# A change to a kernel

A Trainium2 kernel in raw Bass. Each change is traced through the code before it is run; then its result is given, and at the end why.

## The inputs

From the reference program:

~~~python
D_MODEL = 2048
BATCH = 1
SEQ = 256
DEPTH = 2
CHUNK = 64
Q_BLOCK = 128
N_MEM = 256
MAX_OFFSET = 4096
H_A = 4
DK_A = 64
DV_A = 2 * DK_A
H_B = 6
D_B = 128
FORGET_BIAS_CENTRE = 2.0
H_C = 6
Q_LORA = 512
KV_LORA = 256
D_NOPE = 64
D_ROPE = 32
DV_C = 128
ROPE_THETA = 10000.0
D_MIX = H_A * DV_A + H_B * D_B + H_C * DV_C
SPLIT_SIZES = (H_A * 2 * DK_A, H_A * 2 * DK_A, H_A * DV_A,
               H_B * D_B, H_B * D_B, H_B * D_B, H_B,
               Q_LORA, KV_LORA, D_ROPE)
D_IN = 2 * H_A * 2 * DK_A + H_A * DV_A + 3 * H_B * D_B + H_B + Q_LORA + KV_LORA + D_ROPE
N_BUCKETS = 32
MAX_DISTANCE = 512
H_X = 4
D_X = 128
D_FF = 4096
CONV_W = 3
EPS = 1e-6
NEG_INF = -1e30
kernel_name = "hymba_style_diff_fox_mla_streaming_trunk"
_drawn_inputs = setup_inputs
def setup_inputs(seed: int = 0) -> dict:
    key = jax.random.key(seed)
    ks = jax.random.split(key, 22)
    f32 = jnp.float32
    def nrm(k, shape, scale):
        return jax.random.normal(k, shape, f32) * scale
    def gain(k, shape):
        return 1.0 + 0.05 * jax.random.normal(k, shape, f32)
    x = nrm(ks[0], (BATCH, SEQ, D_MODEL), 1.0)
    mem = nrm(ks[1], (BATCH, N_MEM, D_MODEL), 1.0)
    offset = jax.random.randint(ks[2], (BATCH, 1), 0, MAX_OFFSET, dtype=jnp.int32)
    positions = offset + jnp.arange(SEQ, dtype=jnp.int32)[None, :]
    rel_bias = nrm(ks[3], (N_BUCKETS, H_A), 0.5)
    w_in = nrm(ks[4], (DEPTH, D_MODEL, D_IN), D_MODEL ** -0.5)
    b_forget = FORGET_BIAS_CENTRE + 0.5 * jax.random.normal(ks[5], (DEPTH, H_B), f32)
    lam = nrm(ks[6], (DEPTH, 4, DK_A), 0.1)
    q_norm = gain(ks[7], (DEPTH, Q_LORA))
    kv_norm = gain(ks[8], (DEPTH, KV_LORA))
    w_uq = nrm(ks[9], (DEPTH, Q_LORA, H_C * (D_NOPE + D_ROPE)), Q_LORA ** -0.5)
    w_ukv = nrm(ks[10], (DEPTH, KV_LORA, H_C * (D_NOPE + DV_C)), KV_LORA ** -0.5)
    head_norm = gain(ks[11], (DEPTH, D_MIX))
    w_out = nrm(ks[12], (DEPTH, D_MIX, D_MODEL), D_MIX ** -0.5)
    norm_gains = gain(ks[13], (DEPTH, 6, D_MODEL))
    mem_norm = gain(ks[14], (DEPTH, D_MODEL))
    wq_x = nrm(ks[15], (DEPTH, D_MODEL, H_X * D_X), D_MODEL ** -0.5)
    wkv_x = nrm(ks[16], (DEPTH, D_MODEL, 2 * H_X * D_X), D_MODEL ** -0.5)
    wo_x = nrm(ks[17], (DEPTH, H_X * D_X, D_MODEL), (H_X * D_X) ** -0.5)
    w_up = nrm(ks[18], (DEPTH, D_MODEL, 2 * D_FF), D_MODEL ** -0.5)
    conv_w = nrm(ks[19], (DEPTH, CONV_W, 2 * D_FF), CONV_W ** -0.5)
    conv_b = nrm(ks[20], (DEPTH, 2 * D_FF), 0.02)
    w_down = nrm(ks[21], (DEPTH, D_FF, D_MODEL), D_FF ** -0.5)
    return {"x": x, "mem": mem, "positions": positions, "rel_bias": rel_bias,
            "w_in": w_in, "b_forget": b_forget, "lam": lam, "q_norm": q_norm,
            "kv_norm": kv_norm, "w_uq": w_uq, "w_ukv": w_ukv, "head_norm": head_norm,
            "w_out": w_out, "norm_gains": norm_gains, "mem_norm": mem_norm,
            "wq_x": wq_x, "wkv_x": wkv_x, "wo_x": wo_x, "w_up": w_up,
            "conv_w": conv_w, "conv_b": conv_b, "w_down": w_down}
def setup_inputs(seed=0):
    import zlib
    import numpy as np
    out = dict(_drawn_inputs(seed))
    spreads = {}
    factors = {'conv_b': 2.82}
    for name, (base, spread) in spreads.items():
        noise = np.random.default_rng([zlib.crc32(name.encode()), seed]).standard_normal(out[name].shape)
        drawn = base * np.exp(spread * noise) if base else spread * noise
        out[name] = jnp.asarray(drawn.astype(out[name].dtype))
    for name, factor in factors.items():
        out[name] = (out[name] * factor).astype(out[name].dtype)
    return out
~~~

## The kernel

This version passes the check below. Parts that the changes do not touch are left out, as marked.

~~~python
from contextlib import ExitStack
import numpy as np
import concourse.bass as bass
from concourse import mybir
F32 = mybir.dt.float32
F32R = mybir.dt.float32r
BF16 = mybir.dt.bfloat16
I32 = mybir.dt.int32
ALU = mybir.AluOpType
ACT = mybir.ActivationFunctionType
AX = mybir.AxisListType.X
P = 128
D, SEQ, DEPTH = 2048, 256, 2
TB = SEQ // P
# ... lines 15 to 26 left out
SPL = 4
# ... lines 28 to 38 left out
P_OUT = N_IN
P_MEMK = P_OUT + 32
P_WQ = P_MEMK + 8
P_MEMV = P_WQ + 8
P_WO = P_MEMV + 8
P_UP = P_WO + 8
UPG = 16
# ... lines 46 to 52 stand in the diff
    for _g in (0, 1):
        for _j in PASS_HEAD:
# ... lines 55 to 61 stand in the diff
            else:
                DOWN_SPLITS.append(("N", _q, _j, 2 * _q + _g, len(DOWN_RAW)))
            DOWN_FREED.append(len(DOWN_SPLITS) - 1)
            DOWN_RAW.append((2 * _q + _g, _j))
# ... lines 66 to 72 stand in the diff
NSPLITS = P_DOWN + len(DOWN_SPLITS)
assert len(DOWN_RAW) == 64 and NSPLITS % SPL == 0
SEVEN_AT = [P_DOWN + i for i, s in enumerate(DOWN_SPLITS) if s[0] == "A"]
LAST_SEVEN = [P_DOWN + max(i for i, s in enumerate(DOWN_SPLITS) if s[0] == "C" and s[1] == q) for q in range(2)]
def down_end(k):
    return P_DOWN + max(i for i, s in enumerate(DOWN_SPLITS) if s[0] == "N" and s[3] == k)
assert NPIECES % RAW == 0 and all(p % RAW == 0 for p in (P_OUT, P_MEMK, P_WQ, P_MEMV, P_WO, P_UP, P_DOWN))
G_OUT = len(W_IN_GROUPS)
G_MEMK, G_WQ, G_MEMV, G_WO, G_DOWN, NGROUPS = G_OUT + 4, G_OUT + 6, G_OUT + 8, G_OUT + 9, G_OUT + 13, G_OUT + 17
# ... lines 82 to 87 left out
NCOL = CCONV + 16 * UPG
# ... lines 89 to 95 left out
C_FSGN = C_H1 + DEPTH * KC
# ... lines 97 to 105 left out
for _n in range(HEADS):
    for _j in jobs_of(_n):
        JOB[_j] = len(JOB)
# ... lines 109 to 144 left out
def layer_steps(layer):
    after = {}
# ... lines 147 to 150 left out
    for gi, (name, _, n, _, _) in enumerate(W_IN_GROUPS):
# ... lines 152 to 162 left out
    if layer == 0:
        for i, p in enumerate((24, 26, 28, 30, 32, 34)):
            at(p, ("ind", i))
            at(p + 3, ("bias", i))
        for i, p in enumerate((7, 12, 14, 19)):
# ... lines 168 to 173 left out
    for i, part in enumerate(("abs", "exp", "one", "ln", "log_f")):
# ... lines 175 to 237 left out
    for p in range(P_UP - 2):
# ... lines 239 to 243 left out
        steps.extend(sorted(after.get(p, []), key=lambda s: s[0] != "evac"))
# ... lines 245 to 249 left out
LAYER_STEPS = [layer_steps(layer) for layer in range(DEPTH)]
STEPS = LAYER_STEPS[-1]
def piece_group(p):
    for gi, (_, _, n, _, _) in enumerate(W_IN_GROUPS):
# ... lines 254 to 264 left out
def bank_items():
    items = []
    for layer in range(DEPTH):
# ... lines 268 to 275 left out
ITEM = {key: w for w, key in enumerate(bank_items())}
LAST_ITEMS = {(layer, b): max((w, key) for key, w in ITEM.items() if key[0] == layer and w % 4 == b)[1]
              for layer in range(DEPTH) for b in range(4)}
GROUP = {g[0]: i for i, g in enumerate(W_IN_GROUPS)}
GROUP_END = {}
_p = 0
for _i, _g in enumerate(W_IN_GROUPS):
    _p += _g[2]
    GROUP_END[_i] = _p
for _i in range(4):
    GROUP_END[G_OUT + _i] = P_OUT + OUT_ORDER.index((_i, 7)) + 1
    GROUP_END[G_WO + _i] = P_WO + 2 * (_i + 1)
    GROUP_END[G_DOWN + _i] = down_end(_i) + 1
for _i in range(2):
    GROUP_END[G_MEMK + _i] = P_MEMK + 4 * (_i + 1)
    GROUP_END[G_WQ + _i] = P_WQ + 4 * (_i + 1)
GROUP_END[G_MEMV] = P_MEMV + 8
T_GROUPS = [i for i, g in enumerate(W_IN_GROUPS) if g[1] == "T"] + [G_MEMK, G_MEMK + 1, G_WQ, G_WQ + 1]
# ... lines 294 to 296 left out
TSPLIT = {key: n for n, key in enumerate(k for k in ITEM if k[1][0] in TSPLITTED)}
class Steps:
    def __init__(self, eng, sem):
        self.eng, self.sem, self.n = eng, sem, 0
    def done(self, ins):
        ins.then_inc(self.sem, 1)
        self.n += 1
        self.eng.wait_ge(self.sem, self.n)
def build(nc, stream, x_in, x_t_in, mem_in, mem_t_in, pos_in, consts_in, cols_in, rows_in, lam_in, gains_in, out):
    with ExitStack() as ctx:
        def sem(name):
            return ctx.enter_context(nc.semaphore(name))
# ... lines 309 to 366 left out
        gain_f = sb("gain_f", [P, D], 176 * K)
        comb = sb("comb", [P, 2, 4, 2, P], 80 * K, F32R)
        psum_b = sb("psum_b", [P, 4, 512], 88 * K)
        m1_s = sb("m1_s", [P, 512], 189 * K)
        y_f = sb("y_f", [P, 8, TB, 256], 96 * K)
# ... lines 372 to 438 left out
        split_free = sem("split_free")
# ... lines 440 to 453 left out
        y_sq = sem("y_sq")
# ... lines 455 to 520 left out
        bias_out = sem("bias_out")
        bias_put = sem("bias_put")
        bias_got = sem("bias_got")
        comb_sum = sem("comb_sum")
        comb_hi = sem("comb_hi")
        comb_lo = sem("comb_lo")
        comb_put = sem("comb_put")
# ... lines 528 to 535 stand in the diff
            return acc_free[acc_slot(l, g)], (l * NGROUPS + g) // 2 + 2
        def item_read(l, item):
            w = ITEM[(l, item)]
            return bank_free[w % 4], w // 4 + 2
        def item_done(l, item):
            return bank_done, ITEM[(l, item)] + 1
        def x_block(l, k, i):
            return x_ready, l * 24 + (8 + 8 * k + i + 1)
        def last_square(l, k, tb):
            return y_sq, l * 24 + (15 if k == 1 else 23) + tb
# ... lines 546 to 549 left out
        def last_group(k):
            return G_WO + 3 if k == 1 else G_DOWN + 3
        def pieces_used(l, p):
            return split_free, l * NSPLITS + (SPL + p)
        def raw_done(l, p):
            if p < 0:
                return raw_done(l - 1, NPIECES + p)
# ... lines 557 to 562 stand in the diff
            return JOB[(n, 0)] % 3
        def acc(l, g, b):
            return ps[:, 2 * acc_slot(l, g) + b, :]
        def bank(l, item):
            return ps[:, 4 + ITEM[(l, item)] % 4, :]
        def tsplit_job(item, layer):
            kind, i = item
# ... lines 570 to 586 left out
        comb_hbm = nc.dram_tensor("comb_hbm", (DEPTH * COMBS, P, 4 * 2 * P), F32, kind="Internal").ap()
# ... lines 588 to 590 left out
        def _(sp):
# ... lines 592 to 612 left out
            for l in range(DEPTH):
# ... lines 614 to 619 left out
                with sp.Fori(l * rounds + narrow_rounds, l * rounds + P_DOWN // RAW + 1) as r:
                    for j in range(RAW):
                        sp.wait_ge(lo_ready, r * RAW + (l * (NSPLITS - NPIECES) + j + 1 - RAW))
                        sp.dma_start(raw[:, j, :], stream[r * RAW + j]).then_inc(landed[j], 16)
                def load_comb(n):
                    _, _, j, _, _ = DOWN_SPLITS[SEVEN_AT[n] - P_DOWN]
                    sp.wait_ge(*pieces_used(l, P_DOWN if n < 2 else SEVEN_AT[n - 2] + 4))
# ... lines 627 to 629 left out
                for p in range(P_DOWN + RAW, NPIECES):
                    sp.wait_ge(lo_ready, raw_done(l, p - RAW))
                    sp.dma_start(raw[:, p % RAW, :], stream[l * NPIECES + p]).then_inc(landed[p % RAW], 16)
                    for n, s in enumerate(SEVEN_AT):
                        if p == max(P_DOWN + RAW, P_DOWN + DOWN_SPLITS[s - P_DOWN][4] + 2):
                            load_comb(n)
            for tb in range(TB):
                for k, (b0, b1) in enumerate(OUT_BLOCKS):
# ... lines 638 to 642 left out
        def _(pe):
            pe.sem_inc(split_free, SPL)
# ... lines 645 to 657 left out
            for l in range(DEPTH):
# ... lines 659 to 667 left out
                def take_piece(p):
                    pe.wait_ge(lo_ready, l * NSPLITS + p + 1)
                def nat_mm(g, slot, c0, src, chunks, width, first, last, col=0, woff=0, tbs=range(TB)):
                    hi = w_hi[:, slot, woff:woff + len(chunks) * width].rearrange("p (c n) -> p c n", n=width)
                    lo = w_lo[:, slot, woff:woff + len(chunks) * width].rearrange("p (c n) -> p c n", n=width)
                    for j, c in enumerate(chunks):
                        f, e = first and j == 0, last and j == len(chunks) - 1
                        for tb in tbs:
                            dst = acc(l, g, tb)[:, col:col + width]
# ... lines 677 to 682 left out
                def t_mm(g, slot, src, chunks, first, last):
                    hi = w_hi[:, slot, :].rearrange("p (c n) -> p c n", n=256)
                    lo = w_lo[:, slot, :].rearrange("p (c n) -> p c n", n=256)
                    for j, c in enumerate(chunks):
                        f, e = first and j == 0, last and j == len(chunks) - 1
                        for nt in range(2):
                            pe.matmul(acc(l, g, nt), hi[:, j, nt * P:(nt + 1) * P], src[:, c, :, :],
                                      start=f, stop=False, skip_group_check=True)
                        for nt in range(2):
                            mm = pe.matmul(acc(l, g, nt)[:, SEQ:2 * SEQ], lo[:, j, nt * P:(nt + 1) * P], src[:, c, 0, :],
# ... lines 693 to 696 left out
                def first_chunk():
                    pe.wait_ge(half_hi, 1)
                    pe.wait_ge(x_t_hi, 1)
                    for tb in range(TB):
                        pe.matmul(acc(0, 0, tb), h_t[:, 0, 0, tb * P:(tb + 1) * P], w_hi[:, 0, 0:512],
                                  start=True, stop=False, skip_group_check=True)
                    pe.wait_ge(half_lo, 1)
                    for tb in range(TB):
                        pe.matmul(acc(0, 0, tb), h_t[:, 0, 0, tb * P:(tb + 1) * P], w_lo[:, 0, 0:512],
                                  start=False, stop=False, skip_group_check=True)
                    pe.wait_ge(x_t_done, 1)
                    for tb in range(TB):
                        pe.matmul(acc(0, 0, tb), h_t[:, 0, 1, tb * P:(tb + 1) * P], w_hi[:, 0, 0:512],
                                  start=False, stop=False, skip_group_check=True)
                def w_in_piece(p):
# ... lines 712 to 743 left out
                    mm.then_inc(split_free, 1)
                def up_piece(half, j, p, last_bank=None):
# ... lines 746 to 760 left out
                    mm.then_inc(split_free, 1)
                def up_first(p):
# ... lines 763 to 777 left out
                    mm.then_inc(split_free, 1)
                def piece(p):
                    if p < P_OUT:
                        w_in_piece(p)
                    elif p < P_MEMK:
# ... lines 783 to 787 left out
                        nat_mm(G_OUT + k, p % SPL, 0, o_t, HEAD_ORDER[2 * j:2 * j + 2], 512, j == 0, j == 7).then_inc(split_free, 1)
                    elif p < P_MEMV:
# ... lines 790 to 799 left out
                        t_mm(G_MEMK + k, p % SPL, src, range(4 * j, 4 * j + 4), j == 0, j == 3).then_inc(split_free, 1)
                    elif p < P_WO:
# ... lines 802 to 805 left out
                        if j < 7:
                            nat_mm(G_MEMV, p % SPL, 0, m_t, [2 * j, 2 * j + 1], 512, j == 0, False).then_inc(split_free, 1)
                        else:
                            nat_mm(G_MEMV, p % SPL, 0, m_t, [2 * j, 2 * j + 1], 512, False, True, tbs=(0,)).then_inc(memv_first, 1)
                            nat_mm(G_MEMV, p % SPL, 0, m_t, [2 * j, 2 * j + 1], 512, False, True, tbs=(1,)).then_inc(split_free, 1)
                    elif p < P_UP:
# ... lines 812 to 818 left out
                        nat_mm(G_WO + k, p % SPL, 0, xo_t, [2 * j + 1], 512, False, j == 1, woff=512).then_inc(split_free, 1)
                    else:
                        j = p - P_UP
                        if j == 0:
                            pe.wait_ge(*acc_read(l, G_WO + 2))
                            pe.wait_ge(up_free[0], l * (UPG // 2) + 1)
# ... lines 825 to 830 left out
                def wo_tile(j, tb):
# ... lines 832 to 836 left out
                    mm = nat_mm(G_WO + 3, p % SPL, 0, xo_t, [2 * j, 2 * j + 1], 512, j == 0, j == 1, tbs=(tb,))
                    if tb == 1:
                        mm.then_inc(split_free, 1)
                    elif j == 1:
                        mm.then_inc(wo_first, 1)
                def down_tile(g, p, j, tb):
                    take_piece(p)
                    mm = nat_mm(g, p % SPL, 0, act_t, [2 * j, 2 * j + 1], 512, False, j == 15, tbs=(tb,))
                    if tb == 1:
                        mm.then_inc(split_free, 1)
                    elif j == 15:
                        mm.then_inc(down_first, 1)
# ... lines 849 to 857 left out
                for step in LAYER_STEPS[l]:
# ... lines 859 to 868 left out
                    elif kind == "down":
                        down_tile(G_DOWN + 3 - NGROUPS, step[1], 16 + step[1], step[2])
# ... lines 871 to 886 left out
                    elif kind == "cq_tile":
                        j, tb = step[1:]
                        if j == 0 and tb == 0:
                            take_acc(0)
                            keep_ident(acc(l, 0, 0), BUSY_LAYER)
                        take_piece(j)
                        tile_ready((f"h1_{tb}", j))
                        mm = nat_mm(0, j % SPL, 0, h_t, [2 * j, 2 * j + 1], 512, j == 0, False, tbs=(tb,))
                        if tb == 1:
                            mm.then_inc(split_free, 1)
# ... lines 897 to 949 left out
                    elif kind == "latent_T":
                        pe.wait_ge(c_scaled, l + 1)
                        b = take_bank(step)
                        for kk, c in enumerate(LATENT_CHUNKS[step[1]]):
# ... lines 954 to 957 left out
                    elif kind == "latent_qk_T":
# ... lines 959 to 961 left out
                        for a, src in enumerate((q_nat, k_cat)):
# ... lines 963 to 971 left out
                    elif kind == "S":
# ... lines 973 to 982 left out
                        for job in jobs_of(step[1]):
                            b = take_bank(("S", job))
                            m = job[1]
                            for tb, (o, nk) in enumerate(((0, P), (P, SEQ))):
# ... lines 987 to 996 left out
                    elif kind == "T":
# ... lines 998 to 1004 left out
                        for t, o in enumerate((0, P, 2 * P)):
# ... lines 1006 to 1036 left out
                pe.wait_ge(up_free[1], l * (UPG // 2) + 1)
                for j in range(8):
                    up_piece(1, j, P_UP + 8 + j, last_bank=r_bank if j == 0 else None)
                pe.sem_inc(gate, 1)
                with pe.Fori(0, UPG // 2 - 1) as i:
                    for half in (0, 1):
                        pe.wait_ge(up_free[half], l * (UPG // 2) + i + 2)
# ... lines 1044 to 1050 left out
                def seven_products(s, q, j):
                    n = seven(s)
                    first, last = j == SEVEN[0], j == SEVEN[-1]
                    g0, g1 = G_DOWN + 2 * q, G_DOWN + 2 * q + 1
# ... lines 1055 to 1059 left out
                    product(acc(l, g0, 0), *a12, s % SPL, 512, False, False).then_inc(split_free, 1)
                    take_piece(s + 1)
                    pe.wait_ge(comb_got[n % 2], 16 * (l * len(SEVEN_AT) // 2 + n // 2 + 1))
                    product(acc(l, g1, 0), *s4, (s + 1) % SPL, 0, False, False).then_inc(split_free, 1)
                    take_piece(s + 2)
                    product(ps[:, 5, :], *s1, (s + 2) % SPL, 0, first, last)
                    product(ps[:, 6, :], *s3, (s + 2) % SPL, 512, first, last).then_inc(split_free, 1)
                    take_piece(s + 3)
                    product(ps[:, 7, :], *s2, (s + 3) % SPL, 0, first, last)
                    product(acc(l, g0, 1), *a22, (s + 3) % SPL, 512, False, False).then_inc(split_free, 1)
                pe.wait_ge(up_free[0], l * (UPG // 2) + UPG // 2 + 1)
                for i, (kind, q, j, k, _) in enumerate(DOWN_SPLITS):
                    s = P_DOWN + i
                    if kind == "A":
                        if s == SEVEN_AT[0]:
                            pe.wait_ge(up_free[1], l * (UPG // 2) + UPG // 2 + 1)
                        seven_products(s, q, j)
                    if kind != "N":
# ... lines 1078 to 1096 stand in the diff
                act.wait_ge(landed[rslot], landed_count)
                act.wait_ge(split_free, piece_count)
                act.activation(w_hi[:, slot, 0:width], raw[:, rslot, 0:width], ACT.Copy).then_inc(hi_ready, 1)
            act.dma_start(consts[:], consts_in).then_inc(first_here, 16)
            def hi_tile(dst, chunks, gains, b):
                for kk, c in enumerate(chunks):
# ... lines 1103 to 1105 left out
            def hi_half(dst, chunks, gains, b, tb):
                for kk, c in enumerate(chunks):
# ... lines 1108 to 1115 left out
            for p in range(SPL):
# ... lines 1117 to 1120 left out
                act.wait_ge(split_free, p + 1)
# ... lines 1122 to 1131 left out
            for l in range(DEPTH):
                def split(p):
                    split_hi(p % SPL, p % RAW, raw_landed(l, p)[1], l * NSPLITS + p + 1, piece_width(p))
                def split_down(s):
                    if s >= NSPLITS:
                        split_hi(s % SPL, (s - NSPLITS) % RAW, raw_landed(l + 1, s - NSPLITS)[1], l * NSPLITS + s + 1,
                                 piece_width(s - NSPLITS))
                        return
                    kind, q, j, _, i = DOWN_SPLITS[s - P_DOWN]
                    if kind in "NA":
                        split_hi(s % SPL, i % RAW, raw_landed(l, P_DOWN + i)[1], l * NSPLITS + s + 1)
                    elif kind == "D":
                        act.wait_ge(*raw_landed(l, P_DOWN + i))
                        act.wait_ge(split_free, l * NSPLITS + s + 1)
                        act.activation(w_hi[:, s % SPL, 0:512], raw[:, i % RAW, 512:1024], ACT.Copy).then_inc(hi_ready, 1)
                    else:
                        n = l * len(SEVEN_AT) + seven(s - 2 if kind == "B" else s - 3)
                        act.wait_ge(b_sums, 3 * n + (1 if kind == "B" else 3))
                        act.wait_ge(split_free, l * NSPLITS + s + 1)
                        c = 0 if kind == "B" else 2
                        act.activation(w_hi[:, s % SPL, :], psum_b[:, c:c + 2, :].rearrange("p a n -> p (a n)"),
                                       ACT.Copy).then_inc(hi_ready, 1)
                def split_dyn(p0, j, i, per):
                    q = p0 + j
                    split_hi(q % SPL, q % RAW, (l * (NPIECES // RAW) + i * (per // RAW) + (q // RAW + 1)) * 16,
                             l * NSPLITS + i * per + (q + 1))
# ... lines 1158 to 1168 left out
                def group_done(g, dyn=0):
                    act.wait_ge(*pieces_used(l, dyn + GROUP_END[g]))
# ... lines 1171 to 1183 left out
                        act.wait_ge(xpart_ready, x_by_scalar(l, k))
                        for tb in range(TB):
                            ins = act.activation(xdev[:, tb:tb + 1], xsq[:, tb, 1:2], ACT.Sqrt, scale=1.0 / D, bias=xpart[:, tb, 0:1])
                        ins.then_inc(xdev_ready, 1)
                def t_evac_lo(g):
                    group_done(g)
# ... lines 1190 to 1202 stand in the diff
                                       accum_out=ysq[:, tb, yk % 4:yk % 4 + 1]).then_inc(y_sq, 1)
                def y_square(layer, k, tb):
                    if tb == 1:
                        act.wait_ge(*pieces_used(layer, P_UP if k == 1 else NSPLITS))
                    elif k == 1:
                        act.wait_ge(wo_first, layer + 1)
# ... lines 1209 to 1211 left out
                    act.activation(junk[:, 512 * tb:512 * tb + 512], acc(layer, last_group(k), tb), ACT.Square,
                                   accum_out=ysq[:, tb, 3:4]).then_inc(y_sq, 1)
# ... lines 1214 to 1222 left out
                for step in LAYER_STEPS[l]:
# ... lines 1224 to 1237 left out
                    elif kind == "evac":
                        gi = step[1]
                        if G_OUT <= gi < G_MEMK:
                            y_squares(gi, gi - G_OUT)
                            continue
                        if G_WO <= gi < G_DOWN:
                            y_squares(gi, 4 + gi - G_WO)
                            continue
                        if gi == G_MEMV:
                            act.wait_ge(rstm_ready, 1)
                            act.wait_ge(memv_first, l + 1)
                            act.activation(vx[:, 0, :], acc(l, gi, 0), ACT.Copy, scale=rst_m[:, 0:1]).then_inc(vx_first, 1)
                            group_done(gi)
                            act.activation(vx[:, 1, :], acc(l, gi, 1), ACT.Copy, scale=rst_m[:, 1:2]).then_inc(acc_free[acc_slot(l, gi)], 1)
# ... lines 1252 to 1264 left out
                        for tb in range(TB):
                            a = acc(l, gi, tb)
# ... lines 1267 to 1289 left out
                    elif kind == "bias":
# ... lines 1291 to 1295 left out
                        act.sem_inc(bank_free[ITEM[(l, step)] % 4], 1)
# ... lines 1297 to 1355 left out
                    elif kind == "load_mem_rows":
                        act.wait_ge(*pieces_used(l, P_OUT))
                        act.dma_start(m_nat[:], mem_in.rearrange("(t p) d -> p t d", p=P)).then_inc(mem_here, 16)
                    elif kind == "mem_T":
                        i = step[1]
                        act.wait_ge(*pieces_used(l, P_OUT))
# ... lines 1362 to 1364 left out
                        for kk, c in enumerate(chunks):
                            ins = act.activation(dst[:, c, 0, :], m_x[:, c, :], ACT.Copy, scale=gains[kk])
                        ins.then_inc(mem_hi, 1)
                    elif kind == "mem_stats":
                        tb = step[1]
                        act.wait_ge(mem_here, 16)
                        act.wait_ge(y_sq, l * 24 + 4)
# ... lines 1372 to 1399 left out
                    elif kind == "S":
                        for job in jobs_of(step[1]):
                            j = JOB[job]
                            act.wait_ge(s_ready, l * len(JOB) + j + 1)
                            for tb, (o, nk) in enumerate(((0, P), (P, SEQ))):
# ... lines 1405 to 1415 left out
                def up_tail(i, half, j):
                    g = i * 2 + half
                    if j == 0:
                        act.wait_ge(*pieces_used(l, i * 16 + (P_UP + 8 * half + 8)))
                        act.wait_ge(up_free[1 - half], l * (UPG // 2) + i + (1 + half))
                        act.activation(up_u[:], ps[:, 4 * half:4 * half + 4, SEQ:2 * SEQ], ACT.Copy).then_inc(up_lo_ready, 1)
                    if j == 3:
                        act.wait_ge(up_conv_ready, l * UPG + g + 1)
                        act.activation(up_g[:], up_c[:, 0:2, :], ACT.Gelu_apprx_tanh).then_inc(up_gelu_ready, 1)
                    if j == 5:
                        act.wait_ge(up_mul_ready, l * UPG + g + 2)
                        act.activation(act_t[:, bass.ds(2 * g, 2), 0, :], up_a[:], ACT.Copy).then_inc(up_hi_ready, 1)
                with act.Fori(0, UPG // 2 - 1) as i:
                    for j in range(8):
                        up_split(i, 1, j)
                        up_tail(i, 0, j)
# ... lines 1432 to 1435 left out
                    for j in range(8):
                        split_dyn(P_UP + 16 + SPL, j, i, 16)
                        if j == 1:
                            act.wait_ge(comb_lo, i + (l * COMBS + 1))
                            act.dma_start(comb_hbm[i + l * COMBS],
                                          comb_out[:].rearrange("p a b s -> p (a b s)").bitcast(F32)).then_inc(comb_put, 16)
                        up_tail(i, 1, j)
                for j in range(8):
# ... lines 1444 to 1452 stand in the diff
                        act.dma_start(gain_f[:], gains_in[l * 3 + 2].partition_broadcast(P)).then_inc(gain_here, 16)
                        act.activation(lamv[:, 5:6], ident[:, 0:1], ACT.Sqrt)
                    for q in range(2):
# ... lines 1456 to 1466 stand in the diff
        @block.vector
        def _(dve):
            st = Steps(dve, dve_step)
            def split_lo(slot, rslot, count, width=PW):
                dve.wait_ge(hi_ready, count)
                dve.tensor_tensor(w_lo[:, slot, 0:width], raw[:, rslot, 0:width],
                                  w_hi[:, slot, 0:width].bitcast(F32), ALU.subtract).then_inc(lo_ready, 1)
            dve.sem_inc(up_mul_ready, 1)
            dve.sem_inc(comb_put, 16)
            for s in range(2):
                dve.sem_inc(acc_free[s], 1)
                dve.sem_inc(up_free[s], 1)
            for b in range(4):
                dve.sem_inc(bank_free[b], 1)
            def lo_tile(dst, chunks, gains, b):
                for kk, c in enumerate(chunks):
# ... lines 1483 to 1488 left out
            def lo_half(dst, chunks, gains, b, tb):
                for kk, c in enumerate(chunks):
# ... lines 1491 to 1516 left out
            dve.sem_inc(x_ready, 8)
# ... lines 1518 to 1573 left out
            for l in range(DEPTH):
                def split(p):
                    split_lo(p % SPL, p % RAW, l * NSPLITS + p + 1, piece_width(p))
                def split_down(s):
                    if s >= NSPLITS:
                        split_lo(s % SPL, (s - NSPLITS) % RAW, l * NSPLITS + s + 1, piece_width(s - NSPLITS))
                        return
                    kind, q, j, _, i = DOWN_SPLITS[s - P_DOWN]
                    if kind in "NA":
                        split_lo(s % SPL, i % RAW, l * NSPLITS + s + 1)
                    elif kind == "D":
                        dve.wait_ge(hi_ready, l * NSPLITS + s + 1)
                        dve.tensor_tensor(w_lo[:, s % SPL, 0:512], raw[:, i % RAW, 512:1024],
                                          w_hi[:, s % SPL, 0:512].bitcast(F32), ALU.subtract).then_inc(lo_ready, 1)
                    else:
                        c = 0 if kind == "B" else 2
                        dve.wait_ge(hi_ready, l * NSPLITS + s + 1)
                        dve.tensor_tensor(w_lo[:, s % SPL, :], psum_b[:, c:c + 2, :].rearrange("p a n -> p (a n)"),
                                          w_hi[:, s % SPL, :].bitcast(F32), ALU.subtract).then_inc(lo_ready, 1)
                def first_sums(s):
                    ra, rb = [(P_DOWN + DOWN_SPLITS[s - P_DOWN + d][4]) for d in range(2)]
                    assert ra % RAW + 1 == rb % RAW
                    n = seven(s)
                    if n == 0:
                        dve.wait_ge(*pieces_used(l, P_DOWN - 4))
                    else:
                        dve.wait_ge(lo_ready, l * NSPLITS + SEVEN_AT[n - 1] + 4)
                    dve.wait_ge(*raw_landed(l, ra))
                    dve.wait_ge(*raw_landed(l, rb))
                    dve.tensor_tensor(psum_b[:, 0:2, :], raw[:, ra % RAW:rb % RAW + 1, 0:512],
                                      raw[:, rb % RAW, :].rearrange("p (a n) -> p a n", n=512), ALU.add).then_inc(b_sums, 1)
                def other_sums(s):
                    ra, rb = [(P_DOWN + DOWN_SPLITS[s - P_DOWN + d][4]) % RAW for d in range(2)]
                    n = 3 * (l * len(SEVEN_AT) + seven(s))
                    dve.wait_ge(b_sums, n + 1)
# ... lines 1609 to 1632 stand in the diff
                def read_bank(item):
                    dve.wait_ge(*item_done(l, item))
                    return bank(l, item)
                def free_bank(ins, item):
                    ins.then_inc(bank_free[ITEM[(l, item)] % 4], 1)
                def tsplit(item):
# ... lines 1639 to 1648 left out
                def y_gain(g, yk, yt, gt):
                    k = yk % 4
                    dve.wait_ge(gain_here, l * 48 + 16 * (yk // 4 + 1))
                    dve.wait_ge(*pieces_used(l, GROUP_END[g]))
                    for tb in (1, 0):
                        if tb == 0:
                            dve.wait_ge(y_sq, l * 24 + 2 * yk + 1)
                        ins = dve.tensor_tensor(yt[:, 2 * k:2 * k + 2, tb, :],
                                                acc(l, g, tb).rearrange("p (b n) -> p b n", n=256),
                                                gt[:, 512 * k:512 * k + 512].rearrange("p (b n) -> p b n", n=256), ALU.mult)
                        if tb == 1:
                            ins.then_inc(y_half, 1)
                    st.done(ins)
                    dve.wait_ge(y_sq, l * 24 + 2 * yk + 2)
                    dve.sem_inc(acc_free[acc_slot(l, g)], 1)
# ... lines 1664 to 1666 left out
                def y_part(layer, k):
# ... lines 1668 to 1671 left out
                    dve.sem_inc(ypart_ready, 1)
# ... lines 1673 to 1680 left out
                def x_part(k):
# ... lines 1682 to 1684 left out
                    dve.sem_inc(xpart_ready, 1)
                def x_root(k):
# ... lines 1687 to 1696 left out
                    dve.sem_inc(rstx_ready, 1)
                def y_last(layer, k, tb):
                    yt, gt = (y_a, gain_a) if k == 1 else (y_f, gain_f)
                    dve.wait_ge(*last_square(layer, k, tb))
                    st.done(dve.tensor_tensor(yt[:, 6:8, tb, :], acc(layer, last_group(k), tb).rearrange("p (b n) -> p b n", n=256),
                                              gt[:, 1536:2048].rearrange("p (b n) -> p b n", n=256), ALU.mult))
                def upd_tile(k, tb, i):
                    yt = y_a if k == 1 else y_f
# ... lines 1705 to 1707 left out
                    if k == 1 and i == 0:
                        dve.sem_inc(root_ready, 1)
# ... lines 1710 to 1715 left out
                for step in LAYER_STEPS[l]:
# ... lines 1717 to 1732 left out
                    elif kind == "y_last":
                        k, tb = step[1:]
                        y_last(l if k == 1 else l - 1, k, tb)
                        if tb == 1:
                            dve.sem_inc(acc_free[acc_slot(l if k == 1 else l - 1, last_group(k))], 1)
                    elif kind == "upd_tile":
                        upd_tile(*step[1:])
                    elif kind == "evac":
                        gi = step[1]
                        if gi >= G_OUT:
                            if gi < G_MEMK:
                                y_gain(gi, gi - G_OUT, y_a, gain_a)
# ... lines 1745 to 1754 left out
                            elif gi >= G_WO:
                                y_gain(gi, 4 + gi - G_WO, y_a, gain_a)
# ... lines 1757 to 1781 left out
                    elif step == ("trig", 2):
                        turn_rest(1, 0.0)
                        dve.sem_inc(setup_dve, 1)
                    elif step == ("latent", "rstd"):
                        dve.wait_ge(lat_sq, l + 1)
                        rsqrt(rst[:, 0:4], 0, 4, [(ssq[:, 0:2], Q_LORA, 2), (ssq[:, 2:4], KV_LORA, 2)])
                        dve.sem_inc(rst_ready, 1)
# ... lines 1789 to 1805 left out
                    elif kind == "x_rstd":
# ... lines 1807 to 1809 left out
                        dve.sem_inc(rstx_ready, 1)
# ... lines 1811 to 1814 left out
                    elif kind == "mem_rstd":
                        dve.wait_ge(mem_sq, 2)
                        rsqrt(rst_m[:], 8, 8 + TB, [(ssq[:, 0:TB], D, TB)])
                        dve.sem_inc(rstm_ready, 1)
                    elif kind == "y_rstd":
                        y_rstd()
                    elif kind == "upd" and step[1] == 1 and step[2] in POOLED:
                        dve.wait_ge(*x_block(l, 1, step[2] - 1))
                        dve.wait_ge(*x_pooled(l, step[2]))
                        dve.sem_inc(x_ready, 1)
                    elif kind == "upd":
                        x_update(y_f if step[1] == 2 else y_a, step[2])
# ... lines 1827 to 1921 left out
                    elif kind == "N":
# ... lines 1923 to 1926 left out
                        if hk == "A":
# ... lines 1928 to 1933 left out
                            for tb, (o, nk) in enumerate(((0, P), (P, SEQ))):
# ... lines 1935 to 1965 left out
                dve.sem_inc(gate, 1)
                def up_split(i, half, j):
                    split_dyn(P_UP + 8 * half + SPL, j, i, 16)
                def up_tail(i, half, j):
                    g = i * 2 + half
                    if j == 0:
                        dve.wait_ge(up_lo_ready, l * UPG + g + 1)
                        dve.tensor_tensor(up_u[:], ps[:, 4 * half:4 * half + 4, 0:SEQ], up_u[:], ALU.add).then_inc(up_sum, 1)
                        dve.wait_ge(up_sum, l * UPG + g + 1)
                        dve.tensor_tensor(up_u[:], up_u[:], r_t[:].unsqueeze(1).to_broadcast([P, 4, SEQ]), ALU.mult).then_inc(
                            up_free[half], 1)
                    if j == 2:
                        dve.wait_ge(up_aff_ready, l * UPG + g + 1)
                        for nt in range(4):
                            ins = dve.scalar_tensor_tensor(up_c[:, nt, 1:SEQ], up_u[:, nt, 0:SEQ - 1], cw[:, 4 * nt + 1:4 * nt + 2],
                                                           up_c[:, nt, 1:SEQ], ALU.mult, ALU.add)
                        ins.then_inc(up_tap, 1)
                        dve.wait_ge(up_tap, l * UPG + g + 1)
                        for nt in range(4):
                            ins = dve.scalar_tensor_tensor(up_c[:, nt, 2:SEQ], up_u[:, nt, 0:SEQ - 2], cw[:, 4 * nt:4 * nt + 1],
                                                           up_c[:, nt, 2:SEQ], ALU.mult, ALU.add)
                        ins.then_inc(up_conv_ready, 1)
                    if j == 4:
                        dve.wait_ge(up_gelu_ready, l * UPG + g + 1)
                        dve.tensor_tensor(up_a[:], up_g[:], up_c[:, 2:4, :], ALU.mult).then_inc(up_mul_ready, 1)
                    if j == 6:
                        dve.wait_ge(up_hi_ready, l * UPG + g + 1)
                        dve.tensor_tensor(act_t[:, bass.ds(2 * g, 2), 1, :], up_a[:],
                                          act_t[:, bass.ds(2 * g, 2), 0, :].bitcast(F32), ALU.subtract).then_inc(act_ready, 1)
                def combine(i):
# ... lines 1996 to 1999 left out
                    dve.wait_ge(up_mul_ready, i * 2 + (l * UPG + 2))
# ... lines 2001 to 2006 left out
                with dve.Fori(0, UPG // 2 - 1) as i:
                    for j in range(8):
                        up_split(i, 1, j)
                        up_tail(i, 0, j)
# ... lines 2011 to 2014 left out
                            dve.tensor_tensor(comb_out[:, :, 1, :], comb_s[:], comb_out[:, :, 0, :].bitcast(F32),
                                              ALU.subtract).then_inc(comb_lo, 1)
                    for j in range(8):
                        split_dyn(P_UP + 16 + SPL, j, i, 16)
                        up_tail(i, 1, j)
                for j in range(8):
# ... lines 2021 to 2039 stand in the diff
                    if s + 1 in SEVEN_AT:
                        other_sums(s + 1)
                if l == DEPTH - 1:
                    y_part(l, 2)
                    for tb in range(TB):
                        y_last(l, 2, tb)
                        y_root(l, 2, tb)
                        for b0, b1 in OUT_BLOCKS:
                            xs = x[:, tb, 256 * b0:256 * b1].rearrange("p (b n) -> p b n", n=256)
                            dve.scalar_tensor_tensor(xs, y_f[:, b0:b1, tb, :], rst[:, tb:tb + 1], xs,
                                                     ALU.mult, ALU.add).then_inc(out_ready, 1)
        @block.gpsimd
        def _(pool):
# ... lines 2053 to 2066 left out
            pool.sem_inc(setup_pool, 1)
# ... lines 2068 to 2082 left out
            pool.sem_inc(bias_done, 1)
            for l in range(DEPTH):
                pool.wait_ge(par_here, l * 48 + 48)
                pool.sem_inc(gate, 1)
# ... lines 2087 to 2093 left out
                with pool.Fori(0, UPG // 2) as i:
                    for half in range(2):
                        g = i * 2 + half
                        pool.wait_ge(up_mul_ready, l * UPG + g + 1)
                        pool.tensor_copy(cw[:], cols[:, bass.ds(g * 16 + CCONV, 16)]).then_inc(cw_ready, 1)
                        pool.wait_ge(cw_ready, l * UPG + g + 1)
                        pool.wait_ge(up_free[half], l * (UPG // 2) + i + 2)
                        pool.sem_inc(gate, 1)
# ... lines 2102 to 2105 left out
def _stream(w):
# ... lines 2107 to 2112 left out
    out = np.zeros((DEPTH * NPIECES, P, PW), np.float32)
# ... lines 2114 to 2120 left out
    for l in range(DEPTH):
# ... lines 2122 to 2146 left out
        up = w["w_up"][l].reshape(D, 2, UPG, 256)
        for g in range(UPG):
# ... lines 2149 to 2151 left out
    assert n == DEPTH * NPIECES
    return out
def kernel(**inputs):
# ... lines 2155 to 2157 left out
    cols = np.zeros((DEPTH, P, NCOL), np.float32)
    rows = np.zeros((DEPTH, NROW), np.float32)
    gains = np.zeros((DEPTH * 3, D), np.float32)
    consts = np.zeros((P, NCONST), np.float32)
    for l in range(DEPTH):
# ... lines 2163 to 2173 left out
        conv = conv.reshape(4, 2, UPG, 2, P).transpose(4, 2, 1, 3, 0)
        cols[l, :, CCONV:] = conv.reshape(P, UPG * 16)
# ... lines 2176 to 2207 left out
    arrays = {"stream": _stream(w), "x_in": w["x"].reshape(SEQ, D),
# ... lines 2209 to 2211 left out
              "rows_in": rows, "lam_in": w["lam"].reshape(DEPTH, -1), "gains_in": gains}
# ... lines 2213 to 2219 left out
~~~

## The check

Each version is built for the chip and then run in the instruction-level simulator with its race detector on. The run must end, and the outputs must be finite and agree with the reference within bounds. A version can fail by a data race, a semaphore race, a deadlock, NaN or inf, wrong values, a read of memory that it has not written, or a refusal by the build. The simulator fills memory that was never written with NaN and refuses most reads of bytes that still belong to an earlier tile. The race detector takes semaphore waits and drains, with what follows from them, as order. Queue order serves between TensorE's matmuls and transposes, except in the row-tile case below; on another engine it does not order a compute instruction's write after an earlier compute instruction's read, whatever the distance. It also counts as data races, when nothing orders them, two engines on one PSUM bank and 32-partition quadrant, reads included; two matmuls from different row tiles of one tiling mode into one bank and quadrant; and two Pool instructions in which different Q7 cores both read or both write the same 16 partitions, the cores being counted from each operand's start partition. A wait on an engine's compute instruction covers its earlier compute instructions. Most reads of SBUF or PSUM bytes last written under another tensor's name are refused, padding included.

## Change 1, to the kernel above

~~~diff
--- before.py
+++ after.py
@@ -46,7 +46,8 @@
 P_DOWN = P_UP + 8 * UPG
 NPIECES = P_DOWN + 64
 SEVEN = [0, 2, 4, 6, 8, 10]
-PASS_HEAD, PASS_MID, PASS_TAIL = [1, 3], [0, 5, 2, 7, 4, 9, 6, 11, 8, 13, 10], [12, 14, 15]
+PASS_HEAD, PASS_TAIL = [1, 3], [[14, 15], [12, 14, 15]]
+PASS_MID = [[5, 0, 7, 2, 9, 4, 11, 6, 13, 8, 12, 10], [0, 5, 2, 7, 4, 9, 6, 11, 8, 13, 10]]
 COMBS = UPG // 2 - 1
 DOWN_RAW, DOWN_SPLITS, DOWN_FREED = [], [], []
 for _q in range(2):
@@ -55,7 +56,7 @@
             DOWN_SPLITS.append(("N", _q, _j, 2 * _q + _g, len(DOWN_RAW)))
             DOWN_FREED.append(len(DOWN_SPLITS) - 1)
             DOWN_RAW.append((2 * _q + _g, _j))
-    for _j in PASS_MID:
+    for _j in PASS_MID[_q]:
         for _g in (0, 1):
             if _j in SEVEN:
                 DOWN_SPLITS.append(("AD"[_g], _q, _j, 2 * _q + _g, len(DOWN_RAW)))
@@ -66,7 +67,7 @@
         if _j in SEVEN:
             DOWN_SPLITS += [("B", _q, _j, None, None), ("C", _q, _j, None, None)]
     for _g in (0, 1):
-        for _j in PASS_TAIL:
+        for _j in PASS_TAIL[_q]:
             DOWN_SPLITS.append(("N", _q, _j, 2 * _q + _g, len(DOWN_RAW)))
             DOWN_FREED.append(len(DOWN_SPLITS) - 1)
             DOWN_RAW.append((2 * _q + _g, _j))
@@ -528,8 +529,8 @@
         comb_got = [sem(f"comb_got{i}") for i in range(2)]
         b_sums = sem("b_sums")
         m1_copied = sem("m1_copied")
-        mid_merged = sem("mid_merged")
-        end_merged = sem("end_merged")
+        odd_merged = sem("odd_merged")
+        even_merged = sem("even_merged")
         def acc_slot(l, g):
             return (l * NGROUPS + g) % 2
         def acc_read(l, g):
@@ -557,6 +558,8 @@
             return l * NSPLITS + (p if p < P_DOWN else P_DOWN + DOWN_FREED[p - P_DOWN]) + 1
         def raw_landed(l, p):
             return landed[p % RAW], (l * (NPIECES // RAW) + p // RAW + 1) * 16
+        def tail_at(s):
+            return {P_DOWN + 4: 0, P_DOWN + 6: 2, P_DOWN + 10: 3, P_DOWN + 11: 4, P_DOWN + 12: 5, P_DOWN + 16: 6}.get(s, 1)
         def seven(s):
             return SEVEN_AT.index(s)
         def score_tile_slot(n):
@@ -1078,19 +1081,19 @@
                         continue
                     if j == PASS_HEAD[0]:
                         take_acc(G_DOWN + k)
-                    if j == PASS_TAIL[0] and k % 2 == 1:
-                        pe.wait_ge(mid_merged, 2 * l + q + 1)
-                    if s >= NSPLITS - (2 if l < DEPTH - 1 else len(PASS_TAIL)):
+                    if q == 1 and j == PASS_TAIL[q][0] and k % 2 == 1:
+                        pe.wait_ge(odd_merged, 2 * l + q + 1)
+                    if s >= NSPLITS - (2 if l < DEPTH - 1 else len(PASS_TAIL[q])):
                         continue
                     take_piece(s)
                     if q == 0:
                         pe.wait_ge(act_ready, l * UPG + j + 1)
                     nat_mm(G_DOWN + k, s % SPL, 0, act_t, [2 * j, 2 * j + 1], 512, j == PASS_HEAD[0],
-                           j == PASS_TAIL[-1]).then_inc(split_free, 1)
+                           j == PASS_TAIL[q][-1]).then_inc(split_free, 1)
                 if l == DEPTH - 1:
                     for tb in range(TB):
-                        for i, j in enumerate(PASS_TAIL):
-                            down_tile(G_DOWN + 3, NSPLITS - len(PASS_TAIL) + i, j, tb)
+                        for i, j in enumerate(PASS_TAIL[1]):
+                            down_tile(G_DOWN + 3, NSPLITS - len(PASS_TAIL[1]) + i, j, tb)
         @block.scalar
         def _(act):
             def split_hi(slot, rslot, landed_count, piece_count, width=PW):
@@ -1190,13 +1193,15 @@
                     if T_BEFORE[g] is not None:
                         act.wait_ge(*acc_read(l, T_BEFORE[g]))
                     act.activation(t_lo[:], ps[:, 2 * acc_slot(l, g):2 * acc_slot(l, g) + 2, SEQ:2 * SEQ], ACT.Copy).then_inc(t_lo_ready, 1)
-                def y_squares(g, yk):
+                def y_squares(g, yk, tbs=range(TB)):
                     group_done(g)
                     if yk in (8, 10):
-                        act.wait_ge(end_merged, 2 * l + (yk - 8) // 2 + 1)
+                        act.wait_ge(even_merged, 2 * l + (yk - 8) // 2 + 1)
+                    if yk == 9:
+                        act.wait_ge(odd_merged, 2 * l + 1)
                     if yk > 0:
-                        act.wait_ge(y_sq, l * 24 + 2 * yk)
-                    for tb in range(TB):
+                        act.wait_ge(y_sq, l * 24 + 2 * yk + tbs[0])
+                    for tb in tbs:
                         if tb == 1:
                             act.wait_ge(y_half, l * 10 + yk + (1 if yk < 7 else 0))
                         act.activation(junk[:, 512 * tb:512 * tb + 512], acc(l, g, tb), ACT.Square,
@@ -1444,9 +1449,8 @@
                     up_split(UPG // 2 - 1, 1, j)
                     up_tail(UPG // 2 - 1, 0, j)
                 for s in range(P_DOWN + SPL, NSPLITS + (2 if l < DEPTH - 1 else 0)):
+                    up_tail(UPG // 2 - 1, 1, tail_at(s))
                     split_down(s)
-                    if s < P_DOWN + SPL + 8:
-                        up_tail(UPG // 2 - 1, 1, s - P_DOWN - SPL)
                     if s == P_DOWN + 20:
                         act.wait_ge(act_ready, l * UPG + UPG)
                         act.wait_ge(comb_put, 16 * (l * COMBS + COMBS + 1))
@@ -1456,11 +1460,13 @@
                         if s == LAST_SEVEN[q] + 1:
                             act.wait_ge(*pieces_used(l, LAST_SEVEN[q] - 2))
                             if l + q > 0:
-                                act.wait_ge(end_merged, 2 * l + q)
+                                act.wait_ge(even_merged, 2 * l + q)
                             act.activation(m1_s[:], ps[:, 4, :], ACT.Copy).then_inc(m1_copied, 1)
                     for k in range(3):
-                        if s == down_end(k) + SPL - 1:
+                        if s == down_end(k) + SPL - 1 and (k < 2 or l == DEPTH - 1):
                             y_squares(G_DOWN + k, 8 + k)
+                    if s >= NSPLITS:
+                        y_squares(G_DOWN + 2, 10, (s - NSPLITS,))
                 if l == DEPTH - 1:
                     for tb in range(TB):
                         y_square(l, 2, tb)
@@ -1609,24 +1615,27 @@
                     dve.tensor_tensor(psum_b[:, 2, :], psum_b[:, 0, :], raw[:, rb, 512:1024], ALU.add).then_inc(b_sums, 1)
                     dve.wait_ge(b_sums, n + 2)
                     dve.tensor_tensor(psum_b[:, 3, :], psum_b[:, 2, :], raw[:, ra, 512:1024], ALU.add).then_inc(b_sums, 1)
-                def mid_merge(q):
-                    g = G_DOWN + 2 * q + 1
+                def merge_sums(q):
                     w5, w7, x57 = [psum_b[:, c, :] for c in range(3)]
                     dve.wait_ge(*pieces_used(l, LAST_SEVEN[q] + 1))
                     dve.wait_ge(m1_copied, 2 * l + q + 1)
                     st.done(dve.tensor_tensor(w5, ps[:, 7, :], m1_s[:], ALU.subtract))
                     st.done(dve.tensor_tensor(w7, ps[:, 6, :], w5, ALU.add))
                     st.done(dve.tensor_tensor(w5, ps[:, 5, :], w5, ALU.add))
-                    dve.tensor_tensor(acc(l, g, 0), acc(l, g, 0), w5, ALU.add)
                     st.done(dve.tensor_tensor(x57, ps[:, 6, :], w5, ALU.add))
-                    st.done(dve.tensor_tensor(acc(l, g, 1), acc(l, g, 1), x57, ALU.add))
-                    dve.sem_inc(mid_merged, 1)
-                def end_merge(q):
+                def merge_odd(q):
+                    g = G_DOWN + 2 * q + 1
+                    if q == 0:
+                        dve.wait_ge(*pieces_used(l, GROUP_END[g]))
+                    dve.tensor_tensor(acc(l, g, 0), acc(l, g, 0), psum_b[:, 0, :], ALU.add)
+                    st.done(dve.tensor_tensor(acc(l, g, 1), acc(l, g, 1), psum_b[:, 2, :], ALU.add))
+                    dve.sem_inc(odd_merged, 1)
+                def merge_even(q):
                     g = G_DOWN + 2 * q
                     dve.wait_ge(*pieces_used(l, GROUP_END[g]))
                     dve.tensor_tensor(acc(l, g, 0), acc(l, g, 0), m1_s[:], ALU.add)
                     st.done(dve.tensor_tensor(acc(l, g, 1), acc(l, g, 1), psum_b[:, 1, :], ALU.subtract))
-                    dve.sem_inc(end_merged, 1)
+                    dve.sem_inc(even_merged, 1)
                 def split_dyn(p0, j, i, per):
                     q = p0 + j
                     split_lo(q % SPL, q % RAW, l * NSPLITS + i * per + (q + 1))
@@ -2021,19 +2030,17 @@
                     up_split(UPG // 2 - 1, 1, j)
                     up_tail(UPG // 2 - 1, 0, j)
                 for s in range(P_DOWN + SPL, NSPLITS + (2 if l < DEPTH - 1 else 0)):
-                    if s == P_DOWN + SPL:
-                        first_sums(SEVEN_AT[0])
-                        other_sums(SEVEN_AT[0])
+                    up_tail(UPG // 2 - 1, 1, tail_at(s))
                     split_down(s)
-                    if s < P_DOWN + SPL + 8:
-                        up_tail(UPG // 2 - 1, 1, s - P_DOWN - SPL)
                     for q in range(2):
                         if s == LAST_SEVEN[q] + SPL - 1:
-                            mid_merge(q)
+                            merge_sums(q)
+                            if q == 1:
+                                merge_odd(q)
                     for k in range(3):
                         if s == down_end(k) + SPL - 1:
-                            if k % 2 == 0:
-                                end_merge(k // 2)
+                            (merge_odd if k % 2 else merge_even)(k // 2)
+                        if s == down_end(k) + SPL - 1 + (k == 2 and l < DEPTH - 1):
                             y_gain(G_DOWN + k, 8 + k, y_f, gain_f)
                     if s + 2 in SEVEN_AT:
                         first_sums(s + 2)
~~~

### Trace

1. The hunks in order.
 - Constants: `PASS_MID` and `PASS_TAIL` become per-pass lists. Pass 0 takes j=12 into the middle and starts with 5.
 - The two loops index them by `_q`.
 - `mid_merged`/`end_merged` become `odd_merged`/`even_merged`.
 - `tail_at(s)` is new.
 - PE: the merge wait stays only for q=1, and the tail lengths are indexed.
 - ACT `y_squares` gains `tbs` and an `odd_merged` wait for yk=9. Its loop runs `up_tail` before the split, at new places. The yk=10 squares move to s=NSPLITS and NSPLITS+1 when l=0.
 - DVE: the merges split into `merge_sums`, `merge_odd`, `merge_even` (`psum_b`, `m1_s`, banks 0-3 and 5-7). The explicit first sums are removed, and `y_gain` for k=2 comes one trip later when l=0.

2. Layout, as offsets from P_DOWN.
 - Pass 0: head 0-3; j=5 at 4,5; seven j=0 at 6-9; 7 at 10,11; j=2 at 12-15; 9 at 16,17; j=4 at 18-21; 11 at 22,23; j=6 at 24-27; 13 at 28,29; j=8 at 30-33; 12 at 34,35; j=10 at 36-39; tail 40,41 (g0) and 42,43 (g1).
 - Pass 1: head 44-47, middle 48-81, tail 82-84 (g2) and 85-87 (g3).
 - There are 88 splits and 64 raws, so the assert on `DOWN_RAW` holds. Each pass covers 16 distinct j. `down_end` = 41, 43, 84, 87; `LAST_SEVEN` = 39, 81.

3. Who makes the sums for the first seven, now that the block at `s == P_DOWN + SPL` is gone? SEVEN_AT[0] is 6, so `if s + 2 in SEVEN_AT` fires at s=4 and `if s + 1 in SEVEN_AT` at s=5, both inside the loop. Its raws are 6 and 7, an even pair, as every A/D pair still is. The steps of 8 in the alignment assert allow RAW at most 8. With 8 they are loaded ahead; with 4 they need only splits 2 and 3, already done. Closed.

4. Comb loads. For n=0, `DOWN_SPLITS[...][4] + 2` is 8; n=1 gives 12, n=2 gives 16. The n=2 load waits for `SEVEN_AT[0]+4` = 10 pieces used, which needs raws up to 7 only. The last one in pass 0, n=5 (raw 26, p=28), waits for the seven at 24, whose raws are 18 and 19. No circle.

5. `tail_at`: s=4→0, 5→1, 6→2, 10→3, 11→4, 12→5, 16→6, else 1. Does a repeated 1 do anything, and is 7 lost? ACT acts at 0, 3, 5; DVE at 0, 2, 4, 6; so neither 1 nor 7 has work. Handshakes:
 - ACT 0 and DVE 0 both fall at s=4, ahead of the split. ACT waits there for P_DOWN pieces used, and these need only splits already issued.
 - DVE 2 at s=6 feeds ACT 3 at s=10.
 - DVE 4 at s=11 waits for ACT's gelu at 10.
 - ACT 5 at 12 waits for the multiply at 11.
 - DVE 6 at 16 waits for ACT 12.
 Every producer trip is reachable first. PE's `up_free[1]` wait at s=6 is met by DVE's s=4. `act_ready` = 16 arrives at s=16, before ACT's gain load at s=20 and PE's j=15 at s=41.

6. Removed PE wait for q=0. What keeps banks 4-7 from being restarted at s=48 while DVE and ACT still read them? PE's `take_piece(48)` needs DVE's split 48. That comes after `merge_sums(0)` at s=42, whose reads of banks 5, 6, 7 are each followed by `st.done`, and which waits `m1_copied`, covering ACT's read of bank 4. The transitive order holds.

7. `merge_odd(0)` at s=46 (43+3). It waits `pieces_used(GROUP_END[g])`, 44 pieces, so PE's 42 and 43 into these banks are finished. PE reaches them without any merge wait. Piece 46 takes the same slot only after `acc_free` from `y_gain(9)`, issued after the merge. ACT's yk=9 waits `odd_merged` 2l+1, the count this merge produces. The trip's split 46 needs only piece 42 used, so no cycle forms.

8. Is `psum_b` overwritten between sums and merges? `merge_sums(0)` fills columns 0, 1, 2 at s=42, after 40 pieces were used, so splits B and C have left it. `merge_even(0)` reads column 1 at s=44; `merge_odd(0)` reads 0 and 2 at s=46. `first_sums` for split 48 also falls at s=46, but stands below the merge in the trip. The merge ends in `st.done`, which covers the earlier add too. `m1_s` is rewritten only after `even_merged`.

9. Pass 1. `merge_sums(1)` and `merge_odd(1)` run at s=84 after 82 pieces used. PE then writes only g2 banks (82-84), and holds at 85 for `odd_merged` 2l+2. DVE's split 84 needs piece 80 only. ACT's `m1_copied` comes at s=82. `merge_even(1)` at s=87 waits 85 pieces, which PE supplies. In layer 1, `down_tile` starts at NSPLITS-3 = 85, and splits 85-87 need at most 84 used.

10. Layer 0, yk=10 across two trips. At s=88 ACT splits (85 pieces used needed), then waits `even_merged` 2 and `y_sq` 20, and squares tb=0, giving 21. DVE at 88 multiplies tb=1, raises `y_half` to 10, waits 21, multiplies tb=0, then waits 22. ACT at 89 must first split, which needs piece 85 used and the next layer's raw 1. Can that circle back to DVE, still in trip 88? Piece 85 needs `odd_merged` from s=84 and `lo_ready` of 85. Raw 1 reuses the slot of raw 57 (split 79) with RAW 8, or raw 61 (split 85) with RAW 4, both past. SP's other waits at that point are in left-out lines. ACT then waits `y_sq` 21 and `y_half` 10 and gives 22.

11. Bank use in that exchange: ACT reads tb=0 while DVE reads tb=1, then they swap behind `y_half` and `y_sq`. The Trainium skill's PSUM page counts even two reads on one bank and quadrant as a collision; these waits keep them apart. The `junk` rewrite is ordered by the `y_sq` wait with `tbs[0]`. For layer 1 both parts stay at s=87, with no later trip.

12. Values: the merges add the same terms. In pass 0 the odd merge comes after the final matmul; in pass 1 tail matmuls accumulate with start false on the merged data, whose bits PE had set. No new operand type appears, all of it DVE or ACT on PSUM and SBUF. The riskiest new access is the restart of banks 4-7 at s=48 without a PE wait, closed by `lo_ready` behind `merge_sums`. Next is the split yk=10 handshake, closed by its counts. The forecast is a pass, with residual doubt in left-out lines.

Verdict before the run: it passes the check (chance of passing: 86 in 100).

### Result

The version passed the check.

## Why change 1 passed

A near version failed with a data race:

~~~text
RaceCondition: Single-core race (core 0)
READ(psum_b_101) without proper synchronization with prior op WRITE(psum_b_101) which is DVE instruction #1091, but this READ is only synchronized with DVE instructions through #1088.
Prior Instruction I-14653 : DVE TensorTensor wait:S[landed5]>=640 out=[dt.float32@psum_b_101_set:[[2048, 128], [1, 1024]]] in=[dt.float32@raw_49_set+4096:[[8192, 128], [1024, 2], [1, 512]], dt.float32@raw_49_set+5120:[[8192, 128], [1, 1024]]] op=AluOpType.add  update:S[b_sums]++1
[cut]
~~~

From that version to this one:

~~~diff
--- before.py
+++ after.py
@@ -2033,8 +2033,4 @@
                     up_tail(UPG // 2 - 1, 1, tail_at(s))
                     split_down(s)
-                    if s + 2 in SEVEN_AT:
-                        first_sums(s + 2)
-                    if s + 1 in SEVEN_AT:
-                        other_sums(s + 1)
                     for q in range(2):
                         if s == LAST_SEVEN[q] + SPL - 1:
@@ -2047,4 +2043,8 @@
                         if s == down_end(k) + SPL - 1 + (k == 2 and l < DEPTH - 1):
                             y_gain(G_DOWN + k, 8 + k, y_f, gain_f)
+                    if s + 2 in SEVEN_AT:
+                        first_sums(s + 2)
+                    if s + 1 in SEVEN_AT:
+                        other_sums(s + 1)
                 if l == DEPTH - 1:
                     y_part(l, 2)
~~~

The easiest place to break is the DVE trip s = P_DOWN + 46. `down_end(1)` is P_DOWN + 43, so `merge_odd(0)` runs there and reads `psum_b[:, 0, :]` and `psum_b[:, 2, :]`. These still hold the sums that `merge_sums(0)` left at P_DOWN + 42. The next seven stands at P_DOWN + 48, so `first_sums(s + 2)` falls in the same trip and overwrites `psum_b[:, 0:2, :]`.

This version calls the merge first. Its last add goes through `st.done`, so DVE waits for both merge reads before `first_sums` writes.

The near version had `first_sums` above the merges. Its message names a DVE add into 1024 columns of `psum_b` from raw slots 4 and 5, and a later read that nothing orders after it. Among the sevens only pass 1 pairs use slots 4 and 5, and its first pair is raws 36 and 37. The reader is therefore likely the first add of `merge_odd(0)`. The printed text does not identify the reader.

The rule is the message's: queue order on DVE does not order the read after the write. The Trainium skill's VectorE page agrees for same-engine reads after writes. A wait alone would still leave the merge adding the new raw sums in place of its own column 0. That was not run.

On a chip. No chip run of this version is shown, and a pass in the simulator leaves that open.

The trace in hindsight. The forecast was right. Step 8 decided it: it put both `merge_odd(0)` and `first_sums` for split 48 at s=46 and closed the place with the merge's position above and its `st.done`. Step 12 ranked the restart of banks 4-7 as riskiest, while the near run broke at the `psum_b` place of step 8. The message's 8192-element partition stride over 1024-element slots gives RAW = 8, so step 3's and step 10's branches for 4 were not needed. Step 10 left SP's other waits open because their lines are left out. The pass settles for the simulator that no circle forms there, and that the new `tail_at` places and the two-trip squares hold.

To carry over. When a merge that reads a scratch buffer moves to a later trip of a software-pipelined loop, work out which trip next overwrites that buffer. If it is the same trip, check that the read comes first and is waited for before the overwrite.
